# A change to a kernel

A Trainium2 kernel in raw Bass. Each change is traced through the code before it is run; then its result is given, and at the end why.

## The inputs

From the reference program:

~~~python
D_MODEL = 1024
BATCH = 1
SEQ = 1024
DEPTH = 1
CHUNK = 64
EPS = 1e-6
D_MIX = D_MODEL
SB_HEADS = 8
SB_HEAD_DIM = 64
SB_WIDTH = SB_HEADS * SB_HEAD_DIM
SB_QBLOCK = 128
GDN_HEADS = 4
GDN_HEAD_DIM = 128
GDN_WIDTH = GDN_HEADS * GDN_HEAD_DIM
CONV_WIDTH = 4
SB_QKV_COLS = 3 * SB_WIDTH
GDN_QKV_COLS = 3 * GDN_WIDTH
GDN_GATE_COLS = GDN_WIDTH
IN_COLS = SB_QKV_COLS + GDN_QKV_COLS + GDN_GATE_COLS + 2 * GDN_HEADS
PEER_HEADS = 8
N_KEYS = 128
N_EXPERTS = N_KEYS * N_KEYS
PEER_TOPK = 16
PEER_QDIM = 256
PEER_HALF = PEER_QDIM // 2
PEER_TOKEN_BLOCK = 128
kernel_name = "hybrid_sbattn_gdn_peer_layer"
_drawn_inputs = setup_inputs
def setup_inputs(seed: int = 0) -> dict:
    key = jax.random.key(seed)
    ks = jax.random.split(key, 18)
    f32 = jnp.float32
    nrm = lambda k, shape, sc: jax.random.normal(k, shape, f32) * sc
    dt = jnp.exp(jax.random.uniform(ks[8], (DEPTH, GDN_HEADS), f32, np.log(1e-3), np.log(1e-1)))
    return {
        "x": jax.random.normal(ks[0], (BATCH, SEQ, D_MODEL), f32),
        "norm1_w": 1.0 + nrm(ks[1], (DEPTH, D_MODEL), 0.02),
        "w_in": nrm(ks[2], (DEPTH, D_MODEL, IN_COLS), D_MODEL ** -0.5),
        "sb_q_norm_w": 1.0 + nrm(ks[3], (DEPTH, SB_HEAD_DIM), 0.02),
        "sb_k_norm_w": 1.0 + nrm(ks[4], (DEPTH, SB_HEAD_DIM), 0.02),
        "sb_out_norm_w": 1.0 + nrm(ks[5], (DEPTH, SB_WIDTH), 0.02),
        "gdn_conv_w": nrm(ks[6], (DEPTH, CONV_WIDTH, GDN_QKV_COLS), CONV_WIDTH ** -0.5),
        "gdn_a_log": jnp.log(jax.random.uniform(ks[7], (DEPTH, GDN_HEADS), f32, 1.0, 16.0)),
        "gdn_dt_bias": dt + jnp.log(-jnp.expm1(-dt)),
        "gdn_out_norm_w": 1.0 + nrm(ks[9], (DEPTH, GDN_HEAD_DIM), 0.02),
        "w_out": nrm(ks[10], (DEPTH, D_MIX, D_MODEL), D_MIX ** -0.5),
        "norm2_w": 1.0 + nrm(ks[11], (DEPTH, D_MODEL), 0.02),
        "peer_w_q": nrm(ks[12], (DEPTH, D_MODEL, PEER_HEADS * PEER_QDIM), D_MODEL ** -0.5),
        "peer_sub_keys_1": nrm(ks[13], (DEPTH, PEER_HEADS, N_KEYS, PEER_HALF), PEER_HALF ** -0.5),
        "peer_sub_keys_2": nrm(ks[14], (DEPTH, PEER_HEADS, N_KEYS, PEER_HALF), PEER_HALF ** -0.5),
        "peer_u": nrm(ks[15], (DEPTH, N_EXPERTS, D_MODEL), D_MODEL ** -0.5),
        "peer_v": nrm(ks[16], (DEPTH, N_EXPERTS, D_MODEL), PEER_TOPK ** -0.5),
    }
def setup_inputs(seed=0):
    import zlib
    import numpy as np
    out = dict(_drawn_inputs(seed))
    spreads = {}
    factors = {'sb_q_norm_w': 5.4,
     'sb_k_norm_w': 6.286,
     'sb_out_norm_w': 10.346,
     'gdn_out_norm_w': 15.937,
     'norm2_w': 13.164}
    for name, (base, spread) in spreads.items():
        noise = np.random.default_rng([zlib.crc32(name.encode()), seed]).standard_normal(out[name].shape)
        drawn = base * np.exp(spread * noise) if base else spread * noise
        out[name] = __import__('jax').numpy.asarray(drawn.astype(out[name].dtype))
    for name, factor in factors.items():
        out[name] = (out[name] * factor).astype(out[name].dtype)
    return out
~~~

## The kernel

This version passes the check below. Parts that the changes do not touch are left out, as marked.

~~~python
import math
from contextlib import ExitStack
import concourse.bass as bass
from concourse import mybir
F32 = mybir.dt.float32
BF16 = mybir.dt.bfloat16
U32 = mybir.dt.uint32
ALU = mybir.AluOpType
ACT = mybir.ActivationFunctionType
AX = mybir.AxisListType
P = 128
S, D = 1024, 1024
# ... lines 13 to 15 left out
GH, GD = 4, 128
TAPS = 4
SBW, GW = SBH * SBD, GH * GD
# ... lines 19 to 26 left out
HALF = 512
# ... lines 28 to 45 left out
def conv_count(n):
    return number("gv", n)
# ... lines 48 to 94 left out
    for name, weight, bank in points():
# ... lines 96 to 134 left out
def hybrid_layer_kernel(nc, x, norm1_w, w_in, sb_q_norm_w, sb_k_norm_w, sb_out_norm_w, gdn_conv_w,
# ... lines 136 to 146 left out
    d_gqT = scratch("d_gqT", (NB, P, GH, P))
    d_gkT = scratch("d_gkT", (NB, P, GH, P))
    d_gv = scratch("d_gv", (NB, P, GH, P))
    d_gate = scratch("d_gate", (NB, P, GW))
    d_ab = scratch("d_ab", (NB, P, 2 * GH))
# ... lines 152 to 154 left out
    with ctx:
        def sb(name, shape, dt=F32):
            return ctx.enter_context(nc.sbuf_tensor(name, shape, dt))
        def sem(name):
            return ctx.enter_context(nc.semaphore(name))
        ident = sb("ident", [P, P])
        ones = sb("ones", [P, P])
        later = sb("later", [P, P])
        rest = sb("rest", [P, P])
# ... lines 164 to 171 left out
        a_neg = sb("a_neg", [P, GH])
        dt_b = sb("dt_b", [P, GH])
        w_ab = sb("w_ab", [P, KC, 2 * GH])
# ... lines 175 to 190 left out
        ab_in = sb("ab_in", [P, 2 * GH])
        sm = sb("sm", [P, 192])
        zz = ctx.enter_context(nc.psum_tensor("zz", [P, 2 * HALF], F32))
        rr = ctx.enter_context(nc.psum_tensor("rr", [P, 2 * HALF], F32))
        ox = ctx.enter_context(nc.psum_tensor("ox", [P, 2 * HALF], F32))
        va = ctx.enter_context(nc.psum_tensor("va", [P, 2 * HALF], F32))
        def bank(t, n):
            return t[:, n * HALF:(n + 1) * HALF]
        def heads(ap, h):
            return ap.rearrange("p (h c) -> p h c", h=h)
# ... lines 201 to 219 left out
        mm_bank = [bank(zz, 0)[:, 0:ST], bank(zz, 1)[:, 0:ST]]
        ss_bank = [bank(rr, 0)[:, 0:ST], bank(rr, 1)[:, 0:ST], bank(ox, 0)[:, 0:ST]]
        tr_bank = bank(ox, 1)[:, 0:ST]
        ab_bank = bank(ox, 1)[:, 0:16]
# ... lines 224 to 236 left out
        gqT, gkT, gk, gv, gate = (T(n) for n in range(5))
        subT = heads(T(0, 4), 2 * PH)
        qT, kT_t, v_t = T(5), [T(6), T(22)], [T(7), T(23)]
        x_in = T(5, 2)
        W = 8
        t_xt, t_p = T(W), T(W + 1)
        t_x = [t_xt, T(21)]
        t_dt, t_at, t_qd, t_vb, t_kbg, t_kd = (T(W + n) for n in range(2, 8))
        t_T, t_TT, t_u, t_wT, t_vn = (T(W + n) for n in range(8, 13))
        att_l, att_sp, att_u = [T(W), T(W + 3)], [T(W + 1), T(W + 4)], [T(W + 2), T(W + 5)]
        sq_att, sq_gdn = gate, gk
# ... lines 248 to 251 left out
        n2_diag = heads(T(W + 4, 2), KC)
        hT = T(W + 6, 2)
        pqT = heads(T(W + 8, 4), 2 * PH)
# ... lines 255 to 275 left out
        ex = sm[:, 24:40]
        kbg_w = sm[:, 40:44]
# ... lines 278 to 291 left out
        projected, evacuated, convolved, exp_done = sem("projected"), sem("evacuated"), sem("convolved"), sem("exp_done")
        silu_log, silu_arg = sem("silu_log"), sem("silu_arg")
        silu_done, squared, summed, seeded, normed = (sem("silu_done"), sem("squared"), sem("summed"),
                                                      sem("seeded"), sem("normed"))
        turned, turned_copied = sem("turned"), sem("turned_copied")
        o_stored = [sem(f"o_stored{n}") for n in range(4)]
        tok_stored = [sem(f"tok_stored{n}") for n in range(2)]
        ab_projected, ab_sum, ab_exp, ab_done, ab_stored = (sem("ab_projected"), sem("ab_sum"), sem("ab_exp"), sem("ab_done"),
                                                            sem("ab_stored"))
        wq_landed, wout_early, wout_late = sem("wq_landed"), sem("wout_early"), sem("wout_late")
        gdn_landed, gate_landed = sem("gdn_landed"), sem("gate_landed")
        g_split, g_summed, ex_ready, ex_done = sem("g_split"), sem("g_summed"), sem("ex_ready"), sem("ex_done")
        diags_ready, spread_done, decay_arg, decay_exp = (sem("diags_ready"), sem("spread_done"),
                                                          sem("decay_arg"), sem("decay_exp"))
        qd_exp = sem("qd_exp")
        pairs_done, tt_first = sem("pairs_done"), sem("tt_first")
        x_ready, p_done, p_copied, corr_done, t_ready = (sem("x_ready"), sem("p_done"), sem("p_copied"),
                                                         sem("corr_done"), sem("t_ready"))
        t_corr_done, tt_ready = sem("t_corr_done"), sem("tt_ready")
        start_turned, start_copied = sem("start_turned"), sem("start_copied")
        uw_done, uw_copied = sem("uw_done"), sem("uw_copied")
        ws_done, vn_ready, kv_done, state_ready = sem("ws_done"), sem("vn_ready"), sem("kv_done"), sem("state_ready")
        og_done, og_copied = sem("og_done"), sem("og_copied")
        q_landed = sem("q_landed")
        k_landed = [sem("k_landed0"), sem("k_landed1")]
        vj_landed = [sem("vj_landed0"), sem("vj_landed1")]
# ... lines 318 to 324 stand in the diff
        w_done = sem("w_done")
        pv_done = sem("pv_done")
        o_squared, o_meaned, o_seeded, mix_done = sem("o_squared"), sem("o_meaned"), sem("o_seeded"), sem("mix_done")
        mix_turned, mixT_act, mixT_dve, out_done = sem("mix_turned"), sem("mixT_act"), sem("mixT_dve"), sem("out_done")
        xb_landed, n2_ready = sem("xb_landed"), sem("n2_ready")
        h_done, h_stored, h_squared, h_meaned, h_seeded = (sem("h_done"), sem("h_stored"), sem("h_squared"),
                                                           sem("h_meaned"), sem("h_seeded"))
        hn_done, h_turned, hT_act, hT_dve = sem("hn_done"), sem("h_turned"), sem("hT_act"), sem("hT_dve")
        pq_done, pq_copied, sub_in_b = sem("pq_done"), sem("pq_copied"), sem("sub_in_b")
        sc_done, sc_copied = sem("sc_done"), sem("sc_copied")
        best_shifted, best_exp = sem("best_shifted"), sem("best_exp")
        idx_ready, idx_turned, idxT_ready = sem("idx_ready"), sem("idx_turned"), sem("idxT_ready")
        u_landed = [sem(f"u_landed{k}") for k in range(RU)]
        v_landed = [sem(f"v_landed{k}") for k in range(RV)]
        dotted, v_used, column_done = sem("dotted"), sem("v_used"), sem("column_done")
        gelu_arg, gelu_exp, act_done = sem("gelu_arg"), sem("gelu_exp"), sem("act_done")
        w_turned, w_copied = sem("w_turned"), sem("w_copied")
        h_back, y_done, y_stored = sem("h_back"), sem("y_done"), sem("y_stored")
        n1w = vecs[:, 0:8]
        R_OUT, R_CONV, R_GOUT, R_Q, R_K, R_N2 = 8, 12, 60, 61, 62, 64
        row_loads = [(vec_rows[0:8, :], norm1_w[0].rearrange("(k p) -> k p", p=P)),
                     (vec_rows[R_OUT:R_OUT + 4, :], sb_out_norm_w[0].rearrange("(k p) -> k p", p=P)),
                     (vec_rows[R_CONV:R_CONV + 48, :], gdn_conv_w[0].rearrange("k (c p) -> (k c) p", p=P)),
                     (vec_rows[R_N2:R_N2 + 8, :], norm2_w[0].rearrange("(k p) -> k p", p=P)),
                     (vec_rows[R_GOUT:R_GOUT + 1, :], gdn_out_norm_w[0:1, :]),
                     (vec_rows[R_Q:R_Q + 1, 0:64], sb_q_norm_w[0:1, :]), (vec_rows[R_Q:R_Q + 1, 64:128], sb_q_norm_w[0:1, :]),
                     (vec_rows[R_K:R_K + 1, 0:64], sb_k_norm_w[0:1, :]), (vec_rows[R_K:R_K + 1, 64:128], sb_k_norm_w[0:1, :])]
        pair_loads = [(dt_b[:, :], gdn_dt_bias[0:1, :].to_broadcast([P, GH])),
                      (a_neg[:, :], gdn_a_log[0:1, :].to_broadcast([P, GH]))]
# ... lines 354 to 372 left out
        def _(sp):
# ... lines 374 to 441 left out
            def key_loads(b, j):
# ... lines 443 to 449 left out
                if j >= 2:
                    sp.wait_ge(pv_done, 2 * (t - 1))
                sp.dma_start(v_t[j % 2], d_v[b - j]).then_inc(vj_landed[j % 2], 16)
            def gdn_loads(b):
# ... lines 454 to 456 left out
                for dst, src in ((ab_in[:, :], d_ab), (gkT, d_gkT), (gqT, d_gqT), (gv, d_gv)):
# ... lines 458 to 478 left out
            sp.dma_start(w_ab[:, :, :], w_in[0].rearrange("(k p) n -> p k n", p=P)[:, :, COL_AB:COL_AB + 2 * GH]).then_inc(ab_landed, 16)
# ... lines 480 to 483 left out
            for n, keys in enumerate((peer_sub_keys_1, peer_sub_keys_2)):
                sp.dma_start(heads(sub_in[n], PH), keys[0].rearrange("h k d -> k h d")).then_inc(sub_landed, 16)
# ... lines 486 to 489 left out
            for n in range(2):
                sp.wait_ge(sub_copied, n + 1)
                sp.dma_start(d_subT.rearrange("p (h c) k -> p h c k", c=2)[:, :, n, :],
                             heads(sub_out[n], PH)).then_inc(sub_stored, 16)
# ... lines 494 to 507 left out
                    projection_stored(g)
                    attention_loads(b + 1)
                elif b + 1 < NB:
                    gdn_loads(b + 1)
                    attention_loads(b + 1)
            sp.wait_ge(y_stored, 64 * NB)
        @block.gpsimd
        def _(pool):
            g = nc.gpsimd
            g.memset(ident[:, :], 0.0)
            g.memset(ones[:, :], 1.0)
            g.memset(later[:, :], 1.0)
            g.memset(rest[:, :], 1.0)
            g.memset(visible[:, :], 1.0)
            g.memset(hidden[:, :], NEG)
            g.memset(upto[:, :], 1.0)
            g.memset(levels[:, :, :], 0.0)
            g.memset(mean64[:, :], 1.0 / SBD).then_inc(consts, 1)
            pool.wait_ge(consts, 1)
            for lv in range(6):
                s = 1 << lv
                g.memset(levels[:, lv, :].rearrange("p (a c) -> p a c", c=2 * s)[:, :, s:2 * s], 1.0)
            g.memset(onehot[:, :], 0.0)
            g.iota(iota16[:, :], [[1, TOPK]], base=0, channel_multiplier=0,
                   allow_small_or_imprecise_dtypes=True).then_inc(consts, 1)
            pool.wait_ge(consts, 2)
            def select(m, op, base, pattern, cm, fill=0.0):
# ... lines 535 to 542 stand in the diff
            select(mean64[:, 0:64], ALU.is_ge, 63, [[0, 64]], -1)
            select(mean64[:, 64:128], ALU.is_ge, -64, [[0, 64]], 1)
            for lv in range(6):
                s = 1 << lv
                m = levels[:, lv, :].rearrange("p (a c) -> p a c", c=2 * s)[:, :, s:2 * s]
                last = select(m, ALU.is_ge, 0, [[-2 * s, P // (2 * s)], [0, s]], 1)
            last.then_inc(consts, 1)
            pool.wait_ge(consts, 3)
            g.memset(onehot[:, 31:32], 1.0)
            select(upto[:, 64:128], ALU.is_ge, -64, [[0, 64]], 1)
            for lv in range(6):
                s = 1 << lv
                m = levels[:, lv, :].rearrange("p (a c) -> p a c", c=2 * s)[:, :, s:2 * s]
                last = select(m, ALU.is_ge, s - 1, [[2 * s, P // (2 * s)], [0, s]], -1)
            last.then_inc(consts, 1)
            def gather_u(n):
                b, s = divmod(n, SLOTS)
                if s == 0:
                    pool.wait_ge(idx_ready, b + 1)
                if n >= RU:
                    pool.wait_ge(dotted, n - RU + 1)
                g.indirect_dma_start(u_ring[:, n % RU, :], None, u_rows,
                                     bass.IndirectOffsetOnAxis(idx[b % 2][:, s:s + 1], 0)).then_inc(u_landed[n % RU], 16)
            def gather_v(n):
                b, s = divmod(n, SLOTS)
                if s == 0:
                    pool.wait_ge(idxT_ready, b + 1)
# ... lines 570 to 589 left out
        def _(act):
# ... lines 591 to 593 left out
            def point(*name):
# ... lines 595 to 597 left out
                if i in GELU:
                    act.wait_ge(gelu_arg, GELU[i] + 1)
                    a.activation(gelu_t[:, :], gelu_t[:, :], ACT.Exp, scale=-2.0 * GELU_S).then_inc(gelu_exp, 1)
                if i in TURN:
                    act.wait_ge(w_turned, TURN[i] + 1)
                    a.activation(wT[TURN[i] % 2][:, :], bank(ox, FREE[i])[:, 0:P], ACT.Copy).then_inc(w_copied, 1)
# ... lines 604 to 622 left out
            def columns_to(n):
                while columns[0] < n:
# ... lines 625 to 632 left out
                    a.activation(column[:, m % RC, :], onehot[:, 31 - g:63 - g], ACT.Copy,
                                 scale=wT[b % 2][:, 32 * k + g:32 * k + g + 1]).then_inc(column_done, 1)
            def seed(y, ms, s):
                a.activation(y, ms, ACT.Ln)
                act.drain()
                a.activation(y, y, ACT.Exp, scale=-0.5).then_inc(s, 1)
            def x_squares(g):
# ... lines 640 to 645 left out
                a.activation(y8[:, 0:1], ss8[:, 0:1], ACT.Copy).then_inc(x_squared, 1)
# ... lines 647 to 649 left out
            def x_scale(g):
                act.wait_ge(x_meaned, 2 * g + 2)
                for n in range(SEG):
                    a.activation(x_seg[:, n, :], x_seg[:, n, :], ACT.Copy, scale=r8[:, n:n + 1]).then_inc(x_scaled, 1)
            def x_copies(g):
                if g == 0:
                    act.wait_ge(vecs_ready, 2)
                for n in range(SEG):
                    act.wait_ge(x_turned, SEG * g + n + 1)
                    for k in range(KC):
                        last = a.activation(xT[:, k, n * P:(n + 1) * P], heads(bank(rr if n else zz, k // 4), 4)[:, k % 4, :],
                                            ACT.Copy, scale=n1w[:, k:k + 1])
                    last.then_inc(xT_act, 1)
            def projection(g):
# ... lines 664 to 668 left out
                for n in range(NCH + 9):
                    if n < NCH:
                        act.wait_ge(projected, NCH * g + n + 1)
                        if CH[n][0] in "saz":
                            if n >= 7:
                                act.wait_ge(normed, NCH * g + n - 6)
                            a.activation(s_ring[n % 7], mm_bank[n % 2], ACT.Copy).then_inc(evacuated, 1)
                        else:
# ... lines 677 to 679 left out
                            a.activation(cb[c % 2][:, 3:3 + ST], mm_bank[n % 2], ACT.Copy).then_inc(evacuated, 1)
                    m = n - 1
                    if 0 <= m < NCH and CH[m][0] in "gvz":
# ... lines 683 to 691 left out
                        a.activation(e_ring[c % 2], e_ring[c % 2], ACT.Exp, scale=-1.0)
# ... lines 693 to 710 left out
                    if 0 <= m < NCH and CH[m][0] in "gs":
# ... lines 712 to 716 left out
                        act.drain()
                        a.activation(y_ring[c % 2], y_ring[c % 2], ACT.Exp, scale=-0.5).then_inc(seeded, 1)
                    m = n - 8
                    if 0 <= m < NCH and needs_tokens(m):
                        t = token_count(m) - 1
                        act.wait_ge(turned, TOKS * g + t + 1)
                        if t >= 2:
                            act.wait_ge(tok_stored[t % 2], 16 * ((TOKS // 2) * g + t // 2))
                        a.activation(tok_ring[t % 2], tr_bank, ACT.Copy).then_inc(turned_copied, 1)
                    if n == 2:
                        act.wait_ge(ab_sum, g + 1)
                        a.activation(ab_e, ab_e, ACT.Exp)
                        act.drain()
                        a.activation(ab_e[:, 8:16], ab_e[:, 8:16], ACT.Ln, bias=1.0).then_inc(ab_exp, 1)
                    if g:
                        point("p", g, n)
                act.wait_ge(normed, NCH * (g + 1))
            def w_out_load(k, landed):
                act.dma_start(w_out_c[k], w_out[0][P * k:P * k + P, :]).then_inc(landed, 16)
            def mixing(b):
                t0 = steps_before(b)
                def at(name, k):
                    if b:
                        point(name, b, k)
                at("start", 0)
                act.wait_ge(ex_ready, b + 1)
# ... lines 743 to 753 stand in the diff
                for lv in range(1, 6):
                    act.wait_ge(p_done, 5 * b + lv)
                    a.activation(t_p, bank(zz, 0), ACT.Copy).then_inc(p_copied, 1)
                    at("level", lv - 1)
                act.wait_ge(uw_done, b + 1)
                if b % SEG == 0:
                    for n in range(4):
                        act.wait_ge(o_stored[n], 16 * stores_before(NCH, n) * (b // SEG + 1))
                a.activation(t_u, bank(rr, 1), ACT.Copy)
                a.activation(t_wT, bank(ox, 1), ACT.Copy).then_inc(uw_copied, 1)
                at("state", 0)
                at("state", 1)
                act.wait_ge(og_done, b + 1)
                if b >= 2:
                    act.wait_ge(dotted, SLOTS * (b - 1))
                a.activation(hn_t[b % 2][:, 512:1024], bank(ox, 0), ACT.Copy).then_inc(og_copied, 1)
                act.drain()
                a.activation(sq_gdn, hn_t[b % 2][:, 512:1024], ACT.Square).then_inc(o_squared, 1)
                for k in range(W_EARLY - 1):
                    w_out_load(k, wout_early)
                for j in range(b + 1):
                    t = t0 + j
# ... lines 776 to 781 stand in the diff
                        a.activation(att_l[hg], att_l[hg], ACT.Ln, bias=1.0).then_inc(l_done, 1)
                    if j == 0:
                        act.wait_ge(o_meaned, 3 * b + 1)
                        seed(y12[:, 8:12], ms12[:, 8:12], o_seeded)
                        w_out_load(W_EARLY - 1, wout_early)
                    at("key", j)
                    for hg in range(2):
                        act.wait_ge(arg_done, 2 * t + hg + 1)
                        a.activation(att_u[hg], att_u[hg], ACT.Exp).then_inc(w_done, 1)
                act.wait_ge(pv_done, 2 * (t0 + b + 1))
                for k in range(W_EARLY, KC):
                    w_out_load(k, wout_late)
                act.wait_ge(o_meaned, 3 * b + 2)
                a.activation(sq_att, bank(ox, 0), ACT.Square).then_inc(o_squared, 1)
                at("mix", 0)
                act.wait_ge(o_meaned, 3 * b + 3)
                seed(y12[:, 0:8], ms12[:, 0:8], o_seeded)
                act.wait_ge(mix_turned, b + 1)
                for k in range(4):
                    last = a.activation(mixT[:, k * P:(k + 1) * P], bank(rr, 0)[:, k * P:(k + 1) * P], ACT.Copy,
                                        scale=vecs[:, R_OUT + k:R_OUT + k + 1])
                last.then_inc(mixT_act, 1)
                at("out", 0)
                at("out", 1)
                if b == 0:
                    act.wait_ge(wq_landed, 16)
                    for k in range(KC):
                        a.activation(w_q_sb[:, k, :], w_q_sb[:, k, :], ACT.Copy, scale=vecs[:, R_N2 + k:R_N2 + k + 1])
                act.wait_ge(out_done, b + 1)
                for k in range(KC):
                    last = a.activation(n2_diag[:, k, :], ident[:, :], ACT.Copy, scale=vecs[:, R_N2 + k:R_N2 + k + 1])
                last.then_inc(n2_ready, 1)
                act.wait_ge(h_turned, 2 * b + 1)
                a.activation(hT[:, 0:512], bank(rr, 0), ACT.Copy).then_inc(hT_act, 1)
                a.activation(hn_t[b % 2][:, :], h_sb, ACT.Square, accum_out=ssh)
                act.drain()
                a.activation(yh, ssh, ACT.Copy).then_inc(h_squared, 1)
# ... lines 819 to 821 left out
                def scores_of(q):
                    act.wait_ge(sc_done, 4 * b + q + 1)
                    a.activation(sc[:, 2 * q:2 * q + 2, :, :],
                                 bank(zz if q < 2 else rr, q % 2).rearrange("p (h c k) -> p h c k", h=2, c=2),
                                 ACT.Copy, scale=rh).then_inc(sc_copied, 1)
                for q in range(4):
# ... lines 828 to 833 left out
                    a.activation(pqT[:, 4 * q:4 * q + 4, :], heads(bank(zz if q < 2 else rr, q % 2), 4),
                                 ACT.Copy).then_inc(pq_copied, 1)
# ... lines 836 to 857 left out
                a.activation(idxT[b % 3][:, :], bank(zz, 1)[:, 0:P], ACT.Copy).then_inc(idxT_ready, 1)
# ... lines 859 to 864 left out
            for n in range(2):
                act.wait_ge(sub_turned, n + 1)
                a.activation(sub_out[n], (rr, zz)[n][:, :], ACT.Copy).then_inc(sub_copied, 1)
# ... lines 868 to 876 left out
        def _(dve):
# ... lines 878 to 896 left out
            def spread(ap, h, n):
                return ap.unsqueeze(2).to_broadcast([P, h, n])
            def every(ap, h):
                return ap.unsqueeze(1).to_broadcast([P, h, ap.shape[1]])
            def newton(r, y, ms, a):
# ... lines 902 to 905 left out
                v.scalar_tensor_tensor(r, a, -3.0, y, ALU.add, ALU.mult)
                dve.drain()
            def one_over_one_plus(e):
                v.tensor_scalar(e, e, 1.0, BIG, ALU.add, ALU.min)
# ... lines 910 to 920 left out
            def x_mean(g):
                dve.wait_ge(x_squared, g + 1)
                v.tensor_scalar(ms8, ss8, 1.0 / D, EPS, ALU.mult, ALU.add).then_inc(x_meaned, 1)
# ... lines 924 to 937 left out
            def ab_first(g):
# ... lines 939 to 941 left out
                v.tensor_tensor(ab_y3, ab3[:, :, 0:4], every(dt_b[:, :], SEG), ALU.add)
# ... lines 943 to 945 left out
            def ab_second(g):
                dve.wait_ge(ab_exp, g + 1)
                one_over_one_plus(ab_e[:, 0:8])
                v.scalar_tensor_tensor(ab_o3[:, :, 0:4], ab_y3, 0.0, ab_e3, ALU.max, ALU.add)
# ... lines 950 to 953 left out
            def projection(g):
                for n in range(NCH + 9):
# ... lines 956 to 959 left out
                    if n < NCH and CH[n][0] in "gv":
# ... lines 961 to 967 left out
                        for k in (2, 1, 0):
                            dve.drain()
                            last = v.scalar_tensor_tensor(s_ring[n % 7], cb[c % 2][:, k:k + ST], vecs[:, w[k]:w[k] + 1],
                                                          s_ring[n % 7], ALU.mult, ALU.add)
                        last.then_inc(convolved, 1)
                    m = n - 1
                    if 0 <= m < NCH and CH[m][0] in "gvz":
                        c = silu_count(m) - 1
                        dve.wait_ge(silu_log, SILUS * g + c + 1)
                        v.scalar_tensor_tensor(e_ring[c % 2], s_ring[m % 7], 0.0, e_ring[c % 2], ALU.min,
                                               ALU.subtract).then_inc(silu_arg, 1)
# ... lines 979 to 984 left out
                    if 0 <= m < NCH:
                        kind, ck = CH[m]
                        if kind in "gs":
# ... lines 988 to 993 left out
                            v.scalar_tensor_tensor(t1, ss_bank[c % 3], EPS, t0, ALU.add, ALU.mult)
                            dve.drain()
                            v.scalar_tensor_tensor(t0, t1, -3.0, y, ALU.add, ALU.mult)
                            scale = (vecs[:, R_Q + ck // 4:R_Q + ck // 4 + 1] if kind == "s"
                                     else -0.5 * (GD ** -0.5 if ck < GH else 1.0))
# ... lines 999 to 1005 left out
                        if kind in "gs":
                            v.scalar_tensor_tensor(o_ring[m % 4], s_ring[m % 7], scale, t0, ALU.mult, ALU.mult).then_inc(normed, 1)
# ... lines 1008 to 1012 left out
            def mixing(b):
                t0 = steps_before(b)
                beta = ab_in[:, GH:2 * GH]
                mix = hn_t[b % 2][:, :]
                def at(name, k):
                    if b:
                        point(name, b, k)
                def midway(share):
                    if b:
                        between(share)
                g_next = segment_before(b + 1) if b + 1 < NB else None
                dve.wait_ge(gdn_landed, 64 * (b + 1))
                v.tensor_copy(g_sel[0:64, 0:4], ab_in[0:64, 0:4])
                v.tensor_copy(g_sel[64:128, 4:8], ab_in[64:128, 0:4]).then_inc(g_split, 1)
                if b == 0:
                    v.memset(state, 0.0)
                at("start", 0)
                dve.wait_ge(g_summed, b + 1)
                v.tensor_copy(ex_in[:, 0:4], bank(ox, 1)[:, 0:4])
                v.tensor_copy(ex_in[:, 8:16], bank(ox, 1)[:, 4:12])
                dve.drain()
                v.tensor_tensor(ex_in[0:64, 4:8], ex_in[0:64, 8:12], ex_in[0:64, 0:4], ALU.subtract)
                v.tensor_tensor(ex_in[64:128, 4:8], ex_in[64:128, 12:16], ex_in[64:128, 0:4], ALU.subtract).then_inc(ex_ready, 1)
                v.tensor_tensor(heads(t_xt, 4), every(ident[:, :], 4), spread(ex_in[:, 0:4], 4, P), ALU.mult)
                v.tensor_tensor(heads(t_p, 4), every(ident[:, :], 4), spread(beta, 4, P), ALU.mult).then_inc(diags_ready, 1)
                at("start", 1)
                dve.wait_ge(qd_exp, b + 1)
# ... lines 1040 to 1052 stand in the diff
                v.tensor_tensor(t_qd, t_qd, gqT, ALU.mult)
                dve.drain()
                v.tensor_tensor(t_at, t_dt, bank(zz, 1), ALU.mult)
                dve.drain()
                dve.wait_ge(pairs_done, b + 1)
                v.tensor_tensor(t_at, t_at, bank(rr, 0), ALU.mult)
                v.tensor_tensor(t_dt, t_dt, bank(rr, 1), ALU.mult)
                dve.drain()
                v.tensor_tensor(heads(t_xt, 4), heads(t_at, 4), every(levels[:, 0, :], 4), ALU.mult)
                dve.drain()
                v.tensor_tensor(heads(t_TT, 4), every(ident[:, :], 4), heads(t_xt, 4), ALU.subtract).then_inc(tt_first, 1)
                def level(lv):
                    v.tensor_tensor(heads(t_x[lv % 2], 4), heads(t_at, 4), every(levels[:, lv, :], 4), ALU.mult).then_inc(x_ready, 1)
                level(1)
                at("start", 2)
                for lv in range(1, 6):
                    if lv < 5:
                        if lv > 1:
                            dve.wait_ge(corr_done, 5 * b + lv - 1)
                        else:
                            dve.wait_ge(start_turned, 2 * b + 2)
                        level(lv + 1)
                        dve.wait_ge(t_corr_done, 4 * b + lv)
                        v.tensor_tensor(t_T, t_T, bank(zz, 1), ALU.subtract).then_inc(t_ready, 1)
                    dve.wait_ge(corr_done, 5 * b + lv)
                    v.tensor_tensor(t_TT, t_TT, bank(rr, 0), ALU.subtract).then_inc(tt_ready, 1)
                    at("level", lv - 1)
                dve.wait_ge(uw_copied, b + 1)
                if b % SEG == 0:
                    for n in range(2):
                        dve.wait_ge(tok_stored[n], 16 * (TOKS // 2) * (b // SEG + 1))
                for c in range(2):
                    r = slice(64 * c, 64 * c + 64)
                    dve.wait_ge(ws_done, 2 * b + c + 1)
                    v.tensor_tensor(t_vn[r, :], t_u[r, :], bank(zz, 0)[r, :], ALU.subtract).then_inc(vn_ready, 1)
                    dve.drain()
                    dve.wait_ge(kv_done, 2 * b + c + 1)
                    for h in range(GH):
                        last = v.scalar_tensor_tensor(heads(state, 4)[:, h, :], heads(state, 4)[:, h, :],
                                                      ex[:, 8 + 4 * c + h:9 + 4 * c + h], heads(bank(zz, 1), 4)[:, h, :],
                                                      ALU.mult, ALU.add)
                    last.then_inc(state_ready, 1)
                    at("state", c)
                for j in range(b + 1):
                    t, first = t0 + j, j == 0
                    for hg in range(2):
# ... lines 1099 to 1113 stand in the diff
                        dve.drain()
                        v.tensor_scalar(ms12[:, 8:12], ss12[:, 8:12], 1.0 / GD, EPS, ALU.mult, ALU.add).then_inc(o_meaned, 1)
                    midway(0.5)
                    for hg in range(2):
                        dve.drain()
                        dve.wait_ge(later_done, 2 * t + hg + 1)
                        arg = v.tensor_tensor(att_u[hg], att_u[hg], bank(rr, hg), ALU.subtract)
                        if first:
                            dve.drain()
                            arg = v.tensor_tensor(heads(att_u[hg], 4), heads(att_u[hg], 4), every(hidden[:, :], 4), ALU.add)
                        arg.then_inc(arg_done, 1)
                    if first:
                        dve.wait_ge(o_seeded, 2 * b + 1)
                        newton(r12[:, 8:12], y12[:, 8:12], ms12[:, 8:12], a12[:, 8:12])
                        v.tensor_tensor(heads(mix[:, 512:1024], GH), heads(mix[:, 512:1024], GH), spread(r12[:, 8:12], GH, GD),
                                        ALU.mult)
                        dve.drain()
                        dve.wait_ge(gate_landed, 16 * (b + 1))
                        v.tensor_tensor(mix[:, 512:1024], mix[:, 512:1024], gate, ALU.mult).then_inc(o_meaned, 1)
                    at("key", j)
                at("mix", 0)
                dve.wait_ge(o_squared, 2 * b + 2)
                v.tensor_reduce(ss12[:, 0:8], heads(sq_att, SBH), AX.X, ALU.add)
                dve.drain()
                v.tensor_scalar(ms12[:, 0:8], ss12[:, 0:8], 1.0 / SBD, EPS, ALU.mult, ALU.add).then_inc(o_meaned, 1)
                dve.wait_ge(o_seeded, 2 * b + 2)
                newton(r12[:, 0:8], y12[:, 0:8], ms12[:, 0:8], a12[:, 0:8])
                v.tensor_tensor(heads(mix[:, 0:512], SBH), heads(bank(ox, 0), SBH), spread(r12[:, 0:8], SBH, SBD),
                                ALU.mult).then_inc(mix_done, 1)
                dve.wait_ge(mix_turned, b + 1)
                v.tensor_scalar(mixT[:, 512:1024], bank(rr, 1), vecs[:, R_GOUT:R_GOUT + 1], None, ALU.mult).then_inc(mixT_dve, 1)
                at("out", 0)
                at("out", 1)
                dve.wait_ge(xb_landed, 16 * (b + 1))
                dve.wait_ge(out_done, b + 1)
                v.tensor_tensor(h_sb, zz[:, :], x_in, ALU.add).then_inc(h_done, 1)
# ... lines 1150 to 1152 left out
                v.tensor_scalar(msh, ssh, 1.0 / D, EPS, ALU.mult, ALU.add).then_inc(h_meaned, 1)
# ... lines 1154 to 1158 left out
                v.scalar_tensor_tensor(mix, h_sb, rh, ox[:, :], ALU.mult, ALU.mult).then_inc(hn_done, 1)
# ... lines 1160 to 1187 left out
                for part, ranks, n in ((cand_a, slice(0, 4), TOPK), (cand_b, slice(4, TOPK), 4)):
                    shape = [P, PH, part.shape[2], n]
                    v.tensor_tensor(part, top_v[:, :, 0, ranks].unsqueeze(3).to_broadcast(shape),
                                    top_v[:, :, 1, 0:n].unsqueeze(2).to_broadcast(shape), ALU.add)
# ... lines 1192 to 1219 left out
                v.tensor_tensor(best, best, spread(gsum, PH, TOPK), ALU.subtract).then_inc(best_shifted, 1)
# ... lines 1221 to 1223 left out
                v.scalar_tensor_tensor(i_f, i_f, -12.0, idx_f, ALU.add, ALU.max)
                dve.drain()
                def ranked(rank, c, e):
                    v.tensor_tensor(hot, heads(rank, PH).unsqueeze(3).to_broadcast([P, PH, TOPK, TOPK]),
# ... lines 1228 to 1231 left out
                    v.tensor_reduce(e, hot, AX.X, ALU.add)
                v.tensor_scalar(idx_f, i_f, 4.0, 48.0, ALU.mult, ALU.add)
# ... lines 1234 to 1236 left out
                v.tensor_tensor(at_f, at_f, idx_f, ALU.subtract)
# ... lines 1238 to 1242 left out
                v.scalar_tensor_tensor(idx[b % 2][:, :].rearrange("p (h k) -> p h k", h=PH), e1, float(NK), e2,
                                       ALU.mult, ALU.add)
                v.scalar_tensor_tensor(ci_f, e1, float(NK), e2, ALU.mult, ALU.add).then_inc(idx_ready, 1)
                dve.wait_ge(best_exp, b + 1)
                v.tensor_reduce(gsum, best, AX.X, ALU.add)
# ... lines 1248 to 1250 left out
                v.tensor_tensor(gates[b % 2][:, :].rearrange("p (h k) -> p h k", h=PH), best, spread(gsum, PH, TOPK),
                                ALU.mult).then_inc(gates_done, 1)
                at("top", 4)
            def weights(b):
# ... lines 1255 to 1257 left out
                v.tensor_scalar(gelu_t[:, :], gelu_t[:, :], GELU_C, 1.0, ALU.mult, ALU.add)
# ... lines 1259 to 1269 left out
            def add_rows(b):
                dve.wait_ge(h_back, 64 * (b + 1))
                dve.wait_ge(v_used, SLOTS * (b + 1))
                v.tensor_tensor(y_buf[:, :], va[:, :], y_buf[:, :], ALU.add).then_inc(y_done, 1)
# ... lines 1274 to 1288 left out
        def _(pe):
            t_ = nc.tensor
            summed_v, here, unread = [0], [-1], []
            def point(*name):
# ... lines 1293 to 1296 left out
                if i in TURN:
# ... lines 1298 to 1301 left out
                    turn(bank(ox, FREE[i]), act_w, 1).then_inc(w_turned, 1)
# ... lines 1303 to 1330 left out
            def four(dst, lhs, rhs):
                for h in range(GH):
                    last = mm(heads(dst, 4)[:, h, :], heads(lhs, 4)[:, h, :], heads(rhs, 4)[:, h, :])
                return last
            def x_turns(g):
                for n in range(SEG):
                    pe.wait_ge(x_scaled, SEG * g + n + 1)
                    turn((rr if n else zz)[:, :], x_seg[:, n, :], KC).then_inc(x_turned, 1)
# ... lines 1339 to 1385 left out
            def mixing(b):
# ... lines 1387 to 1395 left out
                mm(bank(ox, 1)[:, 0:4], upto[:, :], ab_in[:, 0:4])
                mm(bank(ox, 1)[:, 4:12], ones[:, :], g_sel).then_inc(g_summed, 1)
                at("start", 0)
                pe.wait_ge(diags_ready, b + 1)
                mm(bank(zz, 0), ones[:, :], t_xt)
                mm(bank(zz, 1), ones[:, :], t_p).then_inc(spread_done, 1)
                turn(bank(ox, 1), gkT, GH).then_inc(start_turned, 1)
# ... lines 1403 to 1407 left out
                turn(bank(ox, 1), t_TT, 4).then_inc(start_turned, 1)
                at("start", 2)
                for lv in range(1, 6):
# ... lines 1411 to 1415 left out
                    four(bank(zz, 0), t_x[lv % 2], t_T).then_inc(p_done, 1)
# ... lines 1417 to 1420 left out
                    if lv < 5:
                        four(bank(zz, 1), t_TT, t_p).then_inc(t_corr_done, 1)
# ... lines 1423 to 1425 left out
                four(bank(rr, 1), t_TT, t_vb)
                four(bank(ox, 1), t_kbg, t_TT).then_inc(uw_done, 1)
                og = bank(ox, 0)
                weights_read()
                pe.wait_ge(uw_copied, b + 1)
                for c in range(2):
                    r = slice(64 * c, 64 * c + 64)
                    if c:
                        pe.wait_ge(state_ready, 2 * b + 1)
                    for h in range(GH):
                        last = mm(heads(bank(zz, 0), 4)[r, h, :], heads(t_wT, 4)[:, h, r], heads(state, 4)[:, h, :])
                    last.then_inc(ws_done, 1)
                    for h in range(GH):
                        mm(heads(og, 4)[r, h, :], heads(t_qd, 4)[:, h, r], heads(state, 4)[:, h, :], h == 0, False)
                    pe.wait_ge(vn_ready, 2 * b + c + 1)
                    for h in range(GH):
                        last = mm(heads(bank(zz, 1), 4)[:, h, :], heads(t_kd, 4)[r, h, :], heads(t_vn, 4)[r, h, :])
                    last.then_inc(kv_done, 1)
                    at("state", c)
                for h in range(GH):
                    last = mm(heads(og, 4)[:, h, :], heads(t_dt, 4)[:, h, :], heads(t_vn, 4)[:, h, :], False, h == GH - 1)
                last.then_inc(og_done, 1)
                pe.wait_ge(state_ready, 2 * b + 2)
                pe.wait_ge(og_copied, b + 1)
                def scores(j):
                    t = t0 + j
# ... lines 1452 to 1458 stand in the diff
                        last.then_inc(z_done, 1)
                pe.wait_ge(q_landed, 16 * (b + 1))
                scores(0)
                midway(0.3)
                for j in range(b + 1):
                    t, first = t0 + j, j == 0
                    for hg in range(2):
                        pe.wait_ge(sp_done, 2 * t + hg + 1)
                        mm(bank(rr, hg), later[:, :], att_sp[hg], first, True).then_inc(later_done, 1)
                    midway(0.7)
                    if j < b:
                        scores(j + 1)
                        for hg in range(2):
                            pe.wait_ge(arg_done, 2 * t + hg + 1)
                            mm(bank(rr, hg), rest[:, :], att_sp[hg], False, True).then_inc(rest_done, 1)
                    at("key", j)
                    for hg in range(2):
                        pe.wait_ge(vj_landed[j % 2], 16 * (loads_before(b, j % 2) + j // 2 + 1))
                        pe.wait_ge(w_done, 2 * t + hg + 1)
                        for h in range(4):
                            c = (2 * h + hg) * SBD
                            last = mm(bank(ox, 0)[:, c:c + SBD], heads(att_u[hg], 4)[:, h, :], v_t[j % 2][:, c:c + SBD],
                                      first and hg == 0 and h == 0, False)
                        last.then_inc(pv_done, 1)
                at("mix", 0)
                pe.wait_ge(mix_done, b + 1)
# ... lines 1485 to 1488 left out
                for n in range(2):
                    for k in range(KC):
                        if n == 0 and k == W_EARLY:
                            pe.wait_ge(wout_late, 16 * (KC - W_EARLY) * (b + 1))
                        last = mm(bank(zz, n), mixT[:, k * P:(k + 1) * P], w_out_c[k][:, n * HALF:(n + 1) * HALF],
# ... lines 1494 to 1501 left out
                for k in range(KC):
                    last = mm(heads(bank(ox, k // 4), 4)[:, k % 4, :], ones[:, :], n2_diag[:, k, :])
# ... lines 1504 to 1507 left out
                pair = (zz, rr)
                def scores_of(q):
                    pe.wait_ge(pq_copied, 4 * b + q + 1)
                    for c in range(4):
                        last = mm(heads(bank(pair[q // 2], q % 2), 4)[:, c, :], pqT[:, 4 * q + c, :], subT[:, 4 * q + c, :])
                    last.then_inc(sc_done, 1)
                for q in range(4):
# ... lines 1515 to 1518 left out
                    for c in range(4):
                        col = (4 * q + c) * P
                        for k in range(KC):
                            last = mm(heads(bank(pair[q // 2], q % 2), 4)[:, c, :], w_q_sb[:, k, col:col + P],
# ... lines 1523 to 1542 left out
                turn(bank(zz, 1), idx_f, 1).then_inc(idx_turned, 1)
# ... lines 1544 to 1550 left out
            for n in range(2):
                turn((rr, zz)[n][:, :], sub_in[n], PH).then_inc(sub_turned, 1)
# ... lines 1553 to 1577 left out
~~~

## The check

Each version is built for the chip and then run in the instruction-level simulator with its race detector on. The run must end, and the outputs must be finite and agree with the reference within bounds. A version can fail by a data race, a semaphore race, a deadlock, NaN or inf, wrong values, a read of memory that it has not written, or a refusal by the build. The simulator fills memory that was never written with NaN and refuses most reads of bytes that still belong to an earlier tile. The race detector takes semaphore waits and drains, with what follows from them, as order. Queue order serves between TensorE's matmuls and transposes, except in the row-tile case below; on another engine it does not order a compute instruction's write after an earlier compute instruction's read, whatever the distance. It also counts as data races, when nothing orders them, two engines on one PSUM bank and 32-partition quadrant, reads included; two matmuls from different row tiles of one tiling mode into one bank and quadrant; and two Pool instructions in which different Q7 cores both read or both write the same 16 partitions, the cores being counted from each operand's start partition. A wait on an engine's compute instruction covers its earlier compute instructions. Most reads of SBUF or PSUM bytes last written under another tensor's name are refused, padding included.

## Change 1, to the kernel above

~~~diff
--- before.py
+++ after.py
@@ -318,7 +318,6 @@
         z_done = sem("z_done")
         l_done = sem("l_done")
         sp_done = sem("sp_done")
-        z_used = sem("z_used")
         later_done = sem("later_done")
         arg_done = sem("arg_done")
         rest_done = sem("rest_done")
@@ -535,8 +534,8 @@
                 return g.affine_select(out=m, in_=m, compare_op=op, fill=fill, base=base, pattern=pattern,
                                        channel_multiplier=cm)
             select(ident[:, :], ALU.not_equal, 0, [[-1, P]], 1, 1.0)
-            select(later[:, :], ALU.is_gt, 0, [[-1, P]], 1)
-            select(rest[:, :], ALU.is_ge, 0, [[1, P]], -1)
+            select(later[:, :], ALU.is_ge, 0, [[-1, P]], 1)
+            select(rest[:, :], ALU.is_gt, 0, [[1, P]], -1)
             select(visible[:, :], ALU.is_gt, 0, [[1, P]], -1)
             select(hidden[:, :], ALU.is_ge, 0, [[-1, P]], 1)
             select(upto[:, :], ALU.is_ge, 0, [[1, P]], -1)
@@ -743,11 +742,20 @@
                 a.activation(ex, ex_in, ACT.Exp).then_inc(ex_done, 1)
                 act.wait_ge(spread_done, b + 1)
                 a.activation(t_qd, bank(zz, 0), ACT.Exp).then_inc(qd_exp, 1)
-                act.wait_ge(start_turned, 2 * b + 1)
-                a.activation(gk, bank(ox, 1), ACT.Copy).then_inc(start_copied, 1)
                 at("start", 1)
                 act.wait_ge(decay_arg, b + 1)
                 a.activation(t_dt, t_dt, ACT.Exp).then_inc(decay_exp, 1)
+                beta = ab_in[:, GH:2 * GH]
+                for h in range(GH):
+                    a.activation(kbg_w[:, h:h + 1], ex[:, h:h + 1], ACT.Copy, scale=beta[:, h:h + 1])
+                    a.activation(heads(t_vb, 4)[:, h, :], heads(gv, 4)[:, h, :], ACT.Copy, scale=beta[:, h:h + 1])
+                act.drain()
+                act.wait_ge(start_turned, 2 * b + 1)
+                for h in range(GH):
+                    a.activation(heads(t_kd, 4)[:, h, :], heads(bank(ox, 1), 4)[:, h, :], ACT.Copy, scale=ex[:, 4 + h:5 + h])
+                    last = a.activation(heads(t_kbg, 4)[:, h, :], heads(bank(ox, 1), 4)[:, h, :], ACT.Copy,
+                                        scale=kbg_w[:, h:h + 1])
+                last.then_inc(start_copied, 1)
                 act.wait_ge(start_turned, 2 * b + 2)
                 a.activation(t_T, bank(ox, 1), ACT.Copy).then_inc(start_copied, 1)
                 at("start", 2)
@@ -776,6 +784,9 @@
                     for hg in range(2):
                         act.wait_ge(z_done, 2 * t + hg + 1)
                         a.activation(att_l[hg], bank(zz, hg), ACT.Abs)
+                        if t:
+                            act.wait_ge(pv_done, 2 * t - 1 + hg)
+                        a.activation(att_u[hg], bank(zz, hg), ACT.Copy)
                         act.drain()
                         a.activation(att_l[hg], att_l[hg], ACT.Exp, scale=-1.0)
                         act.drain()
@@ -1040,13 +1051,6 @@
                 v.tensor_tensor(heads(t_dt, 4), heads(bank(zz, 0), 4), spread(ex_in[:, 0:4], 4, P), ALU.subtract)
                 dve.drain()
                 v.tensor_scalar(t_dt, t_dt, 0.0, None, ALU.min).then_inc(decay_arg, 1)
-                dve.wait_ge(ex_done, b + 1)
-                v.tensor_tensor(kbg_w, beta, ex[:, 0:4], ALU.mult)
-                v.tensor_tensor(heads(t_vb, 4), heads(gv, 4), spread(beta, 4, P), ALU.mult)
-                dve.wait_ge(start_copied, 2 * b + 1)
-                v.tensor_tensor(heads(t_kd, 4), heads(gk, 4), spread(ex[:, 4:8], 4, P), ALU.mult)
-                dve.drain()
-                v.tensor_tensor(heads(t_kbg, 4), heads(gk, 4), spread(kbg_w, 4, P), ALU.mult)
                 midway(0.5)
                 dve.wait_ge(decay_exp, b + 1)
                 v.tensor_tensor(heads(t_dt, 4), heads(t_dt, 4), every(upto[:, :], 4), ALU.mult)
@@ -1099,15 +1103,11 @@
                         dve.wait_ge(l_done, 2 * t + hg + 1)
                         if j:
                             dve.wait_ge(rest_done, 2 * (t - b) - 1 + hg)
-                        sp = v.scalar_tensor_tensor(att_sp[hg], bank(zz, hg), 0.0, att_l[hg], ALU.max, ALU.add)
+                        sp = v.scalar_tensor_tensor(att_sp[hg], att_u[hg], 0.0, att_l[hg], ALU.max, ALU.add)
                         if first:
                             dve.drain()
                             sp = v.tensor_tensor(heads(att_sp[hg], 4), heads(att_sp[hg], 4), every(visible[:, :], 4), ALU.mult)
                         sp.then_inc(sp_done, 1)
-                        if t:
-                            dve.wait_ge(pv_done, 2 * t - 1 + hg)
-                        v.scalar_tensor_tensor(att_u[hg], bank(zz, hg), 0.0, att_l[hg], ALU.min,
-                                               ALU.subtract).then_inc(z_used, 1)
                     if first:
                         dve.wait_ge(o_squared, 2 * b + 1)
                         v.tensor_reduce(ss12[:, 8:12], heads(sq_gdn, GH), AX.X, ALU.add)
@@ -1452,7 +1452,7 @@
                     pe.wait_ge(k_landed[j % 2], 16 * (loads_before(b, j % 2) + j // 2 + 1))
                     for hg in range(2):
                         if t:
-                            pe.wait_ge(z_used, 2 * t - 1 + hg)
+                            pe.wait_ge(l_done, 2 * t - 1 + hg)
                         r = slice(64 * hg, 64 * hg + 64)
                         for h in range(4):
                             last = mm(heads(bank(zz, hg), 4)[:, h, :], heads(kT_t[j % 2], 4)[r, h, :], heads(qT, 4)[r, h, :])
~~~

### Trace

1. The hunks, in order.
 - `z_used` is no longer created.
 - The selects of `later` and `rest` swap `is_gt` and `is_ge`.
 - ACT's block start loses the copy of ox bank 1 into `gk`. After `decay_exp` it gains writes of `kbg_w`, `t_vb`, `t_kd` and `t_kbg`, with `start_copied` on the last.
 - ACT's attention loop gains a copy of zz bank hg into `att_u[hg]` behind a `pv_done` wait.
 - DVE loses the kbg/vb/kd group with its waits on `ex_done` and `start_copied`.
 - DVE's softplus reads `att_u[hg]` in place of zz, and the min/subtract with its `pv_done` wait goes.
 - PE's `scores` waits on `l_done` in place of `z_used`.

2. Arithmetic of the masks. The value for `later` is p - c, so it now keeps p >= c. As the stationary operand it gives out[c] = the sum over p >= c of sp[p], which includes key c itself. `rest` has value c - p and now keeps p < c. The two still partition all keys, so after `later` and `rest` a block adds its full sum. The old argument was min(z,0) - l - (strictly later sum). Since max(z,0) + l is softplus, min(z,0) - l equals z - softplus(z). The new argument is z minus the inclusive sum, which is the same number. On the first (diagonal) tile, `visible` keeps c > p, so a visible key's own sp survives the mask; the other keys get `NEG` from `hidden`. With z in the low hundreds, fp32 cancellation costs about 1e-5 in the exponent. The body of `mm` is left out; its operands are F32 tensors.

3. Does DVE read `att_u` before ACT fills it? For t=0, hg=0: the ACT order is Abs, Copy to `att_u`, drain, Exp, drain, Ln with `l_done` = 1. DVE's `dve.wait_ge(l_done, 2 * t + hg + 1)` waits for 1, and that covers the earlier Copy. Both tensor inputs are SBUF starting at partition 0, so the operands are legal.

4. Can ACT overwrite `att_u` while PE still reads it? At t=5, hg=1 the wait is `pv_done` >= 10. Step 4 raises it to 9 and 10, so 10 is exactly hg=1 of step 4. At t=1, hg=0 the wait is 1, also right. On a block's first trip, `att_u[0]` is T(10), which is `t_dt`. PE's last read of it ends in `og_done`, and ACT waits `og_done` earlier in the block. `att_u[1]` is T(13), which is `t_vb`; PE reads it before `uw_done`, also waited for. T(13) is part of `n2_diag` too, whose PE reads precede the next block's `spread_done`.

5. Does this wait close a cycle? ACT at step t+1 needs pv(t). PE issues scores(t+1), rest(t), then pv(t). scores(t+1) needs `l_done` of step t, for hg=0 the value 2(t+1)-1 = 2t+1, already posted. rest(t) needs `arg_done`(t), which needs `later_done`(t). pv(t) needs `w_done`(t), which ACT issues before step t+1. Nothing there waits on ACT's step t+1, so it runs through. At the last j there are no scores.

6. `z_used` also protected more than zz. PE used it so that z_done(t+1) implied DVE had finished with `att_l`. Now PE's wait in `scores` before z_done(t+1) is on `l_done`(t). Can ACT's Abs at t+1 overwrite `att_l[hg]` under DVE's softplus of t? Before step t+1, ACT executes `act.wait_ge(arg_done, 2 * t + hg + 1)` for both hg. DVE issues both softplus operations of step t before those arguments, and a wait on an engine's compute instruction covers its earlier compute instructions. The same wait covers DVE's reads of `att_u`.

7. Reuse of zz: DVE no longer touches it in this loop. ACT's Abs and Copy are its only readers, and both precede the Ln that posts `l_done`. PE's rewrite waits on that value, so no two engines meet on the bank. DVE's in-place argument writes `att_u` after its own softplus read; a `dve.drain()` and the `later_done` wait stand between. Its PSUM input is the single `bank(rr, hg)`.

8. ACT's new start group reads `ex`, written by ACT with no drain after it. Queue order alone would not serve. DVE waits `qd_exp` b+1, posted by the ACT instruction after the `ex` write, then posts `decay_arg`, which ACT waits on. That closes the round trip. `kbg_w` is written, then `act.drain()`, then used as `scale`. `ab_in` and `gv` landed before DVE passed `gdn_landed`; ACT's `ex_ready` wait inherits that. [P,1] scales and a PSUM input are legal for an ACTIVATE.

9. Earlier users of T(13) to T(15): `n2_diag`, `hT` and others are touched by ACT, DVE and PE in block b-1. `decay_arg` covers all older DVE work and `spread_done` all older PE work. DVE's later read of `ex` in the state update, with the `ex_done` wait gone, is covered by `qd_exp`.

10. Consumers on PE. `t_vb`, `t_kbg` and `t_kd` formerly came through DVE's `tt_ready`; now they need an ACT semaphore. ACT's copy of `t_T` posts `start_copied` 2b+2 after them all. PE must have that before multiplying by `t_T`, and DVE no longer relays it; the printed DVE lines never relayed 2b+2, so a direct wait in 1411 to 1415 is implied.

11. The weaker place is ox bank 1. PE turns `gkT` there, ACT reads it eight times, then PE's `turn(bank(ox, 1), t_TT, 4)` overwrites it. DVE formerly waited `start_copied` 2b+1 before `tt_first`, so PE could have inherited that order from `tt_first`. With the DVE wait gone, a direct PE wait on `start_copied` 2b+1 is needed. Lines 1403 to 1407 are left out. They have to hold the pair matmuls, the start point and the waits, so a direct wait fits there, but it is not visible.

12. The read also moved behind `at("start", 1)` on ACT. If a point there used ox bank 1, order or progress could fail. The bank in `FREE` is not printed; ox bank 0 is idle at this stage, bank 1 is busy. `start_copied` now follows `decay_arg`, which needs only `spread_done` and `qd_exp`, so a PE wait on it does not feed back.

13. Overwrites of `gv` by SP: the waits are unseen. The `subT` load covers T(0) to T(3), which include `sq_gdn`, so it must follow ACT's later Square and DVE's reduction of it. That places it behind ACT's reads of `gv`.

14. Weighing: the attention rewrite is algebraically sound, and its hazards close on `arg_done`, `pv_done` and `l_done`. The riskiest access is ACT's late read of ox bank 1 against PE's turn of `t_TT`, resting on an unseen `start_copied` wait. If that is missing, a data race comes first. The forecast is a pass.

Verdict before the run: it passes the check (chance of passing: 73 in 100).

### Result

The version passed the check. It also gave the right result on a Trainium2 chip.

## Why change 1 passed

A near version failed with a data race:

~~~text
PsumBankConflict: PSUM bank conflict (core 0): DVE READ(zz) and the earlier Activation READ(zz) both use PSUM bank 0, partitions 0-31, and nothing orders them: the earlier instruction is Activation instruction #210 and engine DVE is only synchronized with Activation instructions through #209.
Prior Instruction I-9466 : ACT Activation out=[dt.float32@work_set+5120:[[12288, 128], [1, 512]]] in=[dt.float32@zz_set:[[1024, 128], [1, 512]], 0, 1, 0] func=ActivationFunctionType.Copy  update:S[z_used]++1
[cut]
~~~

From that version to this one:

~~~diff
--- before.py
+++ after.py
@@ -319,5 +319,4 @@
         l_done = sem("l_done")
         sp_done = sem("sp_done")
-        z_used = sem("z_used")
         later_done = sem("later_done")
         arg_done = sem("arg_done")
@@ -786,11 +785,11 @@
                         act.wait_ge(z_done, 2 * t + hg + 1)
                         a.activation(att_l[hg], bank(zz, hg), ACT.Abs)
+                        if t:
+                            act.wait_ge(pv_done, 2 * t - 1 + hg)
+                        a.activation(att_u[hg], bank(zz, hg), ACT.Copy)
                         act.drain()
                         a.activation(att_l[hg], att_l[hg], ACT.Exp, scale=-1.0)
                         act.drain()
                         a.activation(att_l[hg], att_l[hg], ACT.Ln, bias=1.0).then_inc(l_done, 1)
-                        if t:
-                            act.wait_ge(pv_done, 2 * t - 1 + hg)
-                        a.activation(att_u[hg], bank(zz, hg), ACT.Copy).then_inc(z_used, 1)
                     if j == 0:
                         act.wait_ge(o_meaned, 3 * b + 1)
@@ -1105,5 +1104,5 @@
                         if j:
                             dve.wait_ge(rest_done, 2 * (t - b) - 1 + hg)
-                        sp = v.scalar_tensor_tensor(att_sp[hg], bank(zz, hg), 0.0, att_l[hg], ALU.max, ALU.add)
+                        sp = v.scalar_tensor_tensor(att_sp[hg], att_u[hg], 0.0, att_l[hg], ALU.max, ALU.add)
                         if first:
                             dve.drain()
@@ -1118,5 +1117,4 @@
                     for hg in range(2):
                         dve.drain()
-                        dve.wait_ge(z_used, 2 * t + hg + 1)
                         dve.wait_ge(later_done, 2 * t + hg + 1)
                         arg = v.tensor_tensor(att_u[hg], att_u[hg], bank(rr, hg), ALU.subtract)
@@ -1455,5 +1453,5 @@
                     for hg in range(2):
                         if t:
-                            pe.wait_ge(z_used, 2 * t - 1 + hg)
+                            pe.wait_ge(l_done, 2 * t - 1 + hg)
                         r = slice(64 * hg, 64 * hg + 64)
                         for h in range(4):
~~~

The easiest place to break is zz bank hg, now read twice by ACT and formerly read by DVE as well. Two parts of the change keep it right: `a.activation(att_u[hg], bank(zz, hg), ACT.Copy)` stands before the Ln that posts `l_done`, and the softplus reads `att_u[hg]` instead of zz. One wait on `l_done` therefore covers both ACT reads and the fill of `att_u`. DVE leaves the bank, and PE may rewrite it on `l_done`.

In the near version the Copy followed the Ln and posted `z_used`, while DVE read zz after `l_done` alone. The message says DVE is synchronized only through Activation #209, likely that Ln. It names #210, the Copy, by `S[z_used]` and by output `work_set+5120`, which is T(10) at 512 elements a tile, so `att_u[0]`. The DVE read is likely the softplus. The original kernel escaped because DVE held both non-ACT reads of zz, and ACT's only read came before `l_done`.

The rule, two engines on one bank and 32-partition quadrant with reads included, stands in the check and the message; the Trainium skill's PSUM page reports the same collision on hardware. The near version on a chip: not run.

The new sum stays equal: `later` includes the own key, and z minus softplus(z) is min(z,0) minus log(1+exp(-|z|)).

The trace in hindsight. The forecast was right. Step 7 decided it: both ACT reads of zz precede `l_done`, and DVE no longer reads the bank in that loop. Steps 2 to 6 recount correctly: for example, t=5, hg=1 gives 10, and scores(t+1) needs 2t+1.

Step 12 is unproven in "needs only `spread_done` and `qd_exp`": DVE passes `at("start", 1)`, an unseen point, before `decay_arg`. Its waits on `gdn_landed` and `g_summed` already stand behind `spread_done`, through `diags_ready`. The conclusion survives. Step 10's "DVE no longer relays it" is false of `start_copied` 2b+2: the printed DVE lines waited only for 2b+1, as the same sentence goes on to say.

Steps 10, 11 and 13 rested on left-out lines or guesses: PE's wait on `start_copied`, and SP's waits. So did step 12's view of the free banks. The pass settles in the simulator that some order exists there, without showing which line gives it. The chip result was right too.

To carry over. When a second engine's read of a PSUM bank is added or moved, check that the semaphore awaited before every other engine's later use of that bank and 32-partition quadrant is posted by that read, by a later compute instruction of its engine, or behind a wait or drain that covers the read; an increment on an earlier instruction of the same engine does not cover it.
